# A change to a kernel

A Trainium2 kernel in raw Bass. Each change is traced through the code before it is run; then its result is given, and at the end why.

## The inputs

From the reference program:

~~~python
D_MODEL = 1024
BATCH = 1
SEQ = 512
DEPTH = 2
D_NSA = 512
D_LRU = 512
D_CONV = 512
D_MIX = D_NSA + D_LRU + D_CONV
HEAD_DIM = 64
N_HEADS = D_NSA // HEAD_DIM
N_KV = 2
N_REP = N_HEADS // N_KV
KV_W = N_KV * HEAD_DIM
L_CMP = 32
S_CMP = 16
CMP_HIDDEN = 256
L_SLC = 64
K_SEL = 16
WINDOW = 512
Q_BLOCK = 128
N_BRANCH = 3
ROPE_THETA = 10000.0
LRU_BLOCKS = 8
LRU_BLOCK_W = D_LRU // LRU_BLOCKS
LRU_CONV = 4
LRU_C = 8.0
CONV_K = 31
EPS = 1e-6
NEG = -1e30
FORCE = 1e4
COL_SIZES = (D_NSA, KV_W, KV_W, KV_W, KV_W, KV_W, KV_W, N_HEADS * N_BRANCH,
             D_NSA, D_LRU, D_LRU, D_CONV, D_CONV, D_CONV)
N_IN = D_NSA * 2 + KV_W * 6 + N_HEADS * N_BRANCH + D_LRU * 2 + D_CONV * 3
GRID_W = 64
MEM_LEN = 256
NEG_2 = -1e30
A_HEADS = 8
A_KV_HEADS = 2
B_HEADS = 8
B_KV_HEADS = 2
B_WINDOW = 128
C_HEADS = 8
C_Q_RANK = 256
C_KV_RANK = 128
C_NOPE = 64
C_ROPE = 32
C_V = 64
D_HEADS = 8
D_WIN_R = 8
D_WIN_C = 16
X_HEADS = 4
X_HEAD_DIM = 128
IN_AB = sum(AB_SIZES)
def setup_inputs(seed=0):
    out = dict(first_inputs(seed))
    for name, value in second_inputs(seed + 1).items():
        if name != "x":
            out[name + "_2"] = value
    return out
def setup_inputs(seed=0):
    import zlib
    import numpy as np
    out = dict(_drawn_inputs(seed))
    spreads = {}
    factors = {'norm_g': 3.485,
     'b_gate': 8.0,
     'cmp_pos': 8.0,
     'lru_b_a': 8.0,
     'lru_b_i': 8.0,
     'conv_dw_b': 3.587,
     'conv_ln_g': 6.511,
     'conv_ln_b': 7.163,
     'g_mix_2': 3.475,
     'g_qa_2': 8.0,
     'g_ka_2': 8.0,
     'sink_b_2': 64.0,
     'g_cq_2': 8.0,
     'g_ckv_2': 8.0,
     'rpb_d_2': 6.407,
     'g_xq_2': 7.287,
     'g_mem_2': 4.42}
    for name, (base, spread) in spreads.items():
        noise = np.random.default_rng([zlib.crc32(name.encode()), seed]).standard_normal(out[name].shape)
        drawn = base * np.exp(spread * noise) if base else spread * noise
        out[name] = __import__('jax').numpy.asarray(drawn.astype(out[name].dtype))
    for name, factor in factors.items():
        out[name] = (out[name] * factor).astype(out[name].dtype)
    return out
~~~

## The kernel

This version passes the check below. Parts that the changes do not touch are left out, as marked.

~~~python
from contextlib import ExitStack
import numpy as np
import concourse.bass as bass
from concourse import mybir
F32 = mybir.dt.float32
F32R = mybir.dt.float32r
I32 = mybir.dt.int32
ALU = mybir.AluOpType
ACT = mybir.ActivationFunctionType
AX = mybir.AxisListType
P = 128
T = 512
NT = T // P
D = 1024
DC = D // P
LAYERS = 2
HD = 64
N_CMP = 31
CMP_PAD = 32
L_CMP = 32
S_CMP = 16
CONV_K = 31
LRU_K = 4
FF = 2816
FC = FF // P
FH = FC // 2
MEM = 256
EPS = 1e-6
NEG = -1e30
GRID = 64
CUT = 4
SLOT = CUT * P
RAW_RING = 7
SPLIT_RING = 4
POOL_OUT = (5, 6)
TURN_LAG = 2
VALUE_LAG = 3
OUT_LAG = 7
LN_TILES = 44
NORM_LAG = 3
LOW_LAG = 2
# ... lines 42 to 50 stand in the diff
COLS = dict(zip(
    ("q", "k_c", "v_c", "k_s", "v_s", "k_w", "v_w", "g", "z_nsa", "u_lru", "z_lru", "glu_a", "glu_b", "z_conv"),
    np.cumsum([0, 512, 128, 128, 128, 128, 128, 128, 24, 512, 512, 512, 512, 512]).tolist()))
LATENT_ORDER = (("uq", 0), ("uq", 1), ("qc", 0), ("kc", 0), ("vc", 0), ("qc", 1), ("qc", 2), ("kc", 1), ("vc", 1), ("qc", 3), ("kc", 2),
                ("vc", 2), ("kc", 3), ("vc", 3))
HEAD_KINDS = ("q", "z_nsa", "qn", "qr")
class Strip:
    def __init__(self, part, kind, idx, weight, layer, col, chunks, operand, width=P, cols=T, twice=False, stat=None):
        self.part, self.kind, self.idx, self.weight, self.layer = part, kind, idx, weight, layer
        self.col, self.width, self.chunks, self.operand, self.cols = col, width, chunks, operand, cols
        self.twice, self.stat = twice, stat
        self.whole = kind in ("cmp1", "cmp2")
        self.columns = np.arange(col, col + width)
        if kind in HEAD_KINDS:
            first = col - P * idx + HD * idx
            self.columns = np.concatenate([np.arange(first, first + HD), np.arange(first + 4 * HD, first + 5 * HD)])
class Piece:
    def __init__(self, at, k, m, w, strip):
        self.at, self.k, self.m, self.w, self.strip = at, k, m, w, strip
        self.whole = strip.whole
        self.pool = not self.whole and not (strip.part[0] in ("XK", "XV") and k)
def plan():
    strips = []
    def add(*a, **k):
        strips.append(Strip(*a, **k))
    for l in range(LAYERS):
        for c in range(4):
            for kind in ("z_lru", "u_lru", "glu_b", "glu_a", "z_conv"):
                add(("A", l), kind, c, "w_in", l, COLS[kind] + P * c, DC, ("h1", l))
        b = [("k_c", 0), ("v_c", 0), ("q", 0), ("q", 1), ("c", 0, 0), ("q", 2), ("c", 0, 1), ("q", 3), ("d", 0), ("k_s", 0),
             ("c", 1, 0), ("v_s", 0), ("c", 1, 1), ("k_w", 0), ("d", 1), ("v_w", 0), ("g", 0),
             ("z_nsa", 0), ("z_nsa", 1), ("z_nsa", 2), ("z_nsa", 3)]
        for kind, *i in b:
            if kind == "c":
                add(("B", l), "cmp1", tuple(i), "cmp_w1", (l, i[0]), P * i[1], 16, ("cmp", l, i[0]), cols=2 * N_CMP)
            elif kind == "d":
                add(("B", l), "cmp2", i[0], "cmp_w2", (l, i[0]), 0, 2, ("hid", l, i[0]), width=HD, cols=2 * N_CMP, twice=True)
# ... lines 88 to 93 left out
    for l in range(LAYERS):
# ... lines 95 to 120 left out
        for c in range(4):
            add(("XK", l), "xk", c, "w_xkv_2", l, P * c, DC, ("mem", l), cols=MEM)
        for c in range(4):
            add(("XV", l), "xv", c, "w_xkv_2", l, 512 + P * c, DC, ("mem", l), cols=MEM)
        for c in range(4):
            add(("XQ", l), "xq", c, "w_xq_2", l, P * c, DC, ("h3", l))
# ... lines 127 to 136 left out
    at, pieces = 0, []
# ... lines 138 to 146 left out
def part_range(strips, part):
    ns = [s.n for s in strips if s.part == part]
    return range(ns[0], ns[-1] + 1)
# ... lines 150 to 174 left out
def build(nc, stream, x_in, mem_in, pos_in, par_in, const_in, extra_in, lruw_in, bias_in, out, counts):
    STRIPS, PIECES, _ = plan()
    new = {}
    first_pass = counts is None
    with ExitStack() as ctx:
# ... lines 180 to 186 left out
        def mark(topic, key=None, by=1):
            seen = new.setdefault(topic, {})
            seen["#"] = seen.get("#", 0) + by
            assert key is None or key not in seen, (topic, key)
            if key is not None:
                seen[key] = seen["#"]
            return sem(topic), by
        def after(topic, key=None):
            if key is None:
                return sem(topic), new[topic]["#"]
            if first_pass:
                return sem(topic), 1
            return sem(topic), counts[topic][key]
# ... lines 200 to 230 left out
        LAST_GATE = {l: part_range(STRIPS, ("B", l))[-1] for l in range(LAYERS)}
        def run_of(part):
            rng = part_range(STRIPS, part)
            return rng[:-1] if part[0] == "B" else rng
        def strip_bank(n):
            return bank[2 if n == 2 else 0 if n in LAST_GATE.values() else n % 2]
        bank = [ctx.enter_context(nc.psum_tensor(f"bank{i}", [P, T], F32)) for i in range(8)]
# ... lines 238 to 274 left out
        def tiles(part):
            kind = part[0]
            out = []
            def qk(hi, lo, chunk, rows, cols):
                return hi[rows, chunk, cols], lo[rows, chunk, cols]
            if kind == "NSA":
# ... lines 281 to 298 left out
            elif kind == "AB2":
# ... lines 300 to 303 left out
            elif kind in ("A2", "B2", "C2", "D2"):
                for j in range(4):
                    for i in range(NT):
                        for r in range(2):
# ... lines 308 to 311 left out
                            if kind in ("A2", "B2"):
# ... lines 313 to 315 left out
                                if kind == "B2":
                                    lo, hi = max(0, i - 1), min(NT, i + 2)
                                    ks = slice(P * lo, P * hi)
                                    a = P * (lo - i + 1)
                                    mask = extra("band")[:, a:a + P * (hi - lo)]
                                    sink = PR("sink", 0, h)
                                    yc = 4 + j
                            elif kind == "C2":
# ... lines 324 to 333 left out
                            if kind != "C2":
# ... lines 335 to 339 left out
            else:
                for pair in range(2):
                    for i in range(NT):
                        for r in range(2):
                            h = 2 * pair + r
                            qs = slice(P * i, P * i + P)
                            q = qk(side_hi, side_lo, h, slice(0, P), qs)
                            k = qk(side_hi, side_lo, 4 + pair, slice(0, P), slice(MEM * r, MEM * r + MEM))
                            out.append(dict(q=q, k=k, nk=MEM, mask=None, scale=P ** -0.5, sink=None, gate=None, cmp=False, r=r,
                                            pv=[vx[:, h, b, :] for b in range(MEM // P)], size=2, pos=r, width=P, start=True, stop=True,
                                            y=ybuf[:, 2 * pair:2 * pair + 2, qs], chunks=[2 * pair, 2 * pair + 1]))
# ... lines 351 to 367 left out
        raws, raw = [tmp(0), tmp(1), tmp(5), tmp(8)], [tmp(0), tmp(1)]
# ... lines 369 to 407 left out
        PROGRAM = [("tables",)]
        for l in range(LAYERS):
            PROGRAM += [("norm", ("h1", l), "norm_g", l), ("strips", ("A", l)), ("strips", ("B", l)), ("end",),
                        ("attend", ("NSA", l)), ("split", ("mix", l), (7,)), ("strips", ("PW", l))]
            if l == 1:
                PROGRAM += [("tables2", "2d")]
            PROGRAM += [("strips", ("OUT", l))]
        for l in range(LAYERS):
            if l == 0:
                PROGRAM += [("norm", ("h2", l), "g_mix", l), ("tables2", "1d"), ("strips", ("AB", 0)), ("end",), ("mem", l),
                            ("attend", ("AB2", 0))]
            else:
                PROGRAM += [("norm", ("h2", l), "g_mix", l)]
                PROGRAM += [("strips", ("DN", 0)), ("end",), ("attend", ("D2", 0)),
                            ("strips", ("C", 0)), ("end",), ("mem", l), ("attend", ("C2", 0))]
            PROGRAM += [("split", ("mix2", l), (7,)), ("strips", ("OUT2", l)), ("strips", ("XK", l)), ("strips", ("XV", l)),
                        ("strips", ("XQ", l)), ("end",), ("attend", ("X2", l)),
                        ("split", ("mix3", l), (2, 3)), ("strips", ("XO", l)), ("norm", ("h4", l), "g_ffn", l)]
            for half in range(2):
                PROGRAM += [("strips", ("FF", l, half)), ("strips", ("DOWN", l, half))]
                if (l, half) == (0, 0):
                    PROGRAM += [("tables2", "c")]
        PROGRAM += [("final",)]
        FACTOR = {}
        for l in range(LAYERS):
            FACTOR.update({("A", l): ("h1", l), ("AB", 0) if l == 0 else ("DN", 0): ("h2", l), ("OUT2", l): ("mem", l),
                           ("XQ", l): ("h3", l), ("FF", l, 0): ("h4", l)})
        FACTOR_STRIP = {}
        for part, name in FACTOR.items():
            rng = part_range(STRIPS, part)
            if part[0] == "OUT2":
                FACTOR_STRIP[name] = (rng[6], 0), (rng[7], 0), rng[6]
            elif part[0] == "XQ":
                FACTOR_STRIP[name] = (rng[0] - 1, 0), (rng[0], 6), rng[0]
            elif part == ("A", 0):
                FACTOR_STRIP[name] = (rng[2], 0), (rng[2], 5), rng[0]
            else:
                FACTOR_STRIP[name] = (rng[0], 7), (rng[1], 4), rng[0]
        SOURCE = {}
        for s in STRIPS:
            if s.stat is not None:
                SOURCE.setdefault(s.stat, {})[s.idx] = s.n
        def op_free(name, c):
            kind, l = name
            if name in (("h1", 1), ("h2", 0)):
                i = 0 if kind == "h1" else 1
                return STRIPS[part_range(STRIPS, ("OUT", i))[-1]].pieces[0] if c < 4 else last_of(part_range(STRIPS, ("PW", i))[-1])
            if name == ("h2", 1):
                return last_of(part_range(STRIPS, ("FF", 0, 1))[-1])
            if kind == "h3":
                return STRIPS[part_range(STRIPS, ("OUT2", l))[-1]].pieces[c // 4]
            if kind == "h4":
                return last_of(part_range(STRIPS, ("XQ" if c < 4 else "XO", l))[-1])
# ... lines 461 to 465 left out
        for l in range(LAYERS):
            for part in ("XK", "XV"):
                for n in part_range(STRIPS, (part, l)):
# ... lines 469 to 472 left out
        DEFER = {PROGRAM[i][1] for i in range(len(PROGRAM) - 1) if PROGRAM[i][0] == "strips" and PROGRAM[i + 1][0] == "norm"
                 and PROGRAM[i][1][0] in ("OUT", "XO", "DOWN")}
        BEFORE_ATTENTION = {PROGRAM[i][1] for i in range(len(PROGRAM) - 1) if PROGRAM[i][0] == "strips" and PROGRAM[i + 1][0] == "end"
                            and PROGRAM[i][1][0] != "PW"}
        FOLLOWS = {}
        for i, step in enumerate(PROGRAM):
            if step[0] == "attend":
                FOLLOWS[step[1]] = next(part_range(STRIPS, st[1])[0] for st in PROGRAM[i:] if st[0] == "strips")
        DRAIN = {"NSA": ((), (), (0, 0), (0, 0, 1, 1, 1, 1)),
                 "AB2": ((0, 0), (0, 0, 0), (0, 1, 1), (1, 1, 1, 1, 0, 1)),
                 "C2": ((0, 0), (0, 0, 0), (0, 1, 1), (1, 1, 1, 1, 0, 1)),
                 "D2": ((0,), (0,), (1,), (1,)),
                 "X2": ((), (), (), (0, 0, 1, 1))}
# ... lines 486 to 490 left out
        for step in PROGRAM:
            if step[0] == "attend":
                ts = tiles(step[1])
                family = {"NSA": ("mix", step[1][1]), "X2": ("mix3", step[1][1]), "AB2": ("mix2", 0)}.get(step[1][0], ("mix2", 1))
                for t in ts:
                    t["a"], t["g"] = at_tile, at_group
                    banks = SCORES if step[1][0] == "NSA" and at_tile - ts[0]["a"] < LN_TILES else SCORES + (0,)
                    t["bank"] = banks[(at_tile - ts[0]["a"]) % len(banks)]
                    t["held"] = held.get(t["bank"])
                    held[t["bank"]] = at_tile
# ... lines 501 to 507 left out
        for i, step in enumerate(PROGRAM):
            if step[0] == "end":
                PROGRAM[i] = ("end", ENDS)
# ... lines 511 to 529 left out
        def extras(part):
# ... lines 531 to 534 left out
            if kind == "NSA":
# ... lines 536 to 552 left out
            elif kind == "AB2":
                for k in range(7):
                    at(64 if k == 6 else 16 * (k // 2 + 1) + 8 + k % 2, "split", ("mix2", 0), k)
            elif kind == "D2":
# ... lines 557 to 560 left out
            elif kind == "C2":
# ... lines 562 to 564 left out
            elif kind == "X2":
# ... lines 566 to 591 left out
        def RAW(n):
            return raws[n % 4] if STRIPS[n].part[0] == "AB" else raw[n % 2]
# ... lines 594 to 601 left out
        def first_strip(name):
            return next(s.n for s in STRIPS if s.operand == name)
# ... lines 604 to 635 left out
        def cmp_strip(l, kv, c):
            return next(s.n for s in STRIPS if s.part == ("B", l) and s.kind == "cmp1" and s.idx == (kv, c))
        def taken(n):
            return after("latent_raw" if STRIPS[n].kind == "vc" else "strip_taken", n)
        sp8n, sp16n = small[:, 56:64], small[:, 184:192]
        def stages(n, rng, *after_strip):
            for i, stage in enumerate(after_strip):
                if n - 1 - i >= rng[0]:
                    stage(n - 1 - i)
        def flush(rng, *after_strip):
            for n in range(rng[-1] + 1, rng[-1] + 1 + len(after_strip)):
                for i, stage in enumerate(after_strip):
                    if rng[0] <= n - 1 - i <= rng[-1]:
# ... lines 649 to 651 left out
        def _(sp):
# ... lines 653 to 669 left out
            def swap_rows(n):
                u = STRIPS[n].units[0]
                sp.wait_ge(*after("head_normed" if STRIPS[n].kind in ("qn", "kn") else "strip_taken", n))
                if UNITS[u - 2][0] is None:
# ... lines 674 to 679 left out
            rng = part_range(STRIPS, ("AB", 0))
            for u in range(len(UNITS)):
                for s in STRIPS[rng[0]:rng[-1] + 1]:
                    if u in s.units:
                        m = s.n + 2 if s.kind in ("qn", "kn") else s.n
                        swaps.setdefault(min(last_of(m) + 10, last_of(rng[-1]) + 8), []).append(s.n)
# ... lines 686 to 694 left out
        def _(pe):
# ... lines 696 to 699 left out
            def warm(dst, count):
                for _ in range(count):
                    pe.matmul(bank[dst][:, :], ident, C("causal"), start=True, stop=True)
# ... lines 703 to 724 left out
            def strip(n, fresh, between, held=None):
                s = STRIPS[n]
                if held is not None:
                    pe.wait_ge(*after("maxed", held))
                if n > 2:
                    pe.wait_ge(*taken(n - 1 if n in LAST_GATE.values() else n - 2))
                dst = strip_bank(n)[0:s.out, 0:s.cols]
                for p in s.pieces:
# ... lines 733 to 737 left out
                    for k in range(k0, k0 + m):
# ... lines 739 to 746 left out
                        cols = slice((k - k0) * w, (k - k0) * w + w)
                        if s.whole:
                            ins = pe.matmul(dst, w_raw[:, p % RAW_RING, cols], whole_operand(s.operand, k), start=(k == 0), stop=(k == s.chunks - 1))
                        else:
                            j = SLOT_OF[p]
                            ins = three(dst, (w_hi[:, j, cols], w_lo[:, j, cols]), operand(s.operand, k), k == 0, k == s.chunks - 1)
# ... lines 753 to 755 left out
            def side(n):
# ... lines 757 to 760 left out
                if s.n in TURNS:
                    src, _ = turn_src(s)
                    if s.kind == "v" and s.idx == 1:
                        warm(7, 2)
                    pe.wait_ge(*taken(n))
                    if s.turn >= 2:
                        pe.wait_ge(*after("v_stored", s.turn - 2))
                    for b in range(s.cols // P):
# ... lines 769 to 782 left out
            def rotate(n):
                s = STRIPS[n]
                for u in s.units:
                    rot, _ = UNITS[u]
                    if rot is None:
# ... lines 788 to 809 left out
                    pe.wait_ge(*after("lru_conv", (l, c)))
                    if c == 0:
                        pe.wait_ge(*after("lruw_in", l))
                    else:
                        pe.wait_ge(*after("lru_out", (l, c - 1)))
                    pe.matmul(gate_r, lruw[:, c, :], xc, start=True, stop=True)
                    pe.matmul(gate_i, lruw[:, 4 + c, :], xc, start=True, stop=True).then_inc(*mark("lru_mm", (l, c)))
                if not ends_norm(s):
                    return
                w, _, _, r, _ = head_sums(n)
                pe.wait_ge(*after("head_factor", n))
                if s.kind in ("ckv", "qn"):
                    pe.wait_ge(*after("head_used", n - 1))
                for i in range(NT):
                    for e in range(w):
                        f = r[:, w * i + e:w * i + e + 1].to_broadcast([P, P // w])
                        ins = pe.matmul(bank[6][P // w * e:P // w * e + P // w, P * i:P * i + P], f, ident, start=True, stop=True)
                ins.then_inc(*mark("head_spread", n))
            begun = {}
            def drain(part, steps):
                first = FOLLOWS[part]
                for r in steps:
                    n = first + r
                    if n not in begun:
                        held = [t["a"] for t in ATT[part] if t["bank"] == n % 2]
                        begun[n] = strip(n, True, {}, held[-1])
                    next(begun[n])
            def attend(part):
                ts, between = ATT[part], extras(part)
                steps = DRAIN[part[0]]
                def scores(pair):
                    for t in pair:
                        if t["held"] is not None:
# ... lines 843 to 848 stand in the diff
                        for b in range(NT):
                            for x, y in ((0, 0), (0, 1), (1, 0)):
                                for t in pair:
                                    dst = score_bank(t)[:, CMP_PAD * b:CMP_PAD * b + CMP_PAD]
                                    ins = pe.matmul(dst, t["q"][b][x], t["k"][y], start=(x + y == 0), stop=(x == 1))
                                    if x == 1 and b == NT - 1:
                                        ins.then_inc(*mark("scores", t["a"]))
                        return
                    if part[0] == "C2":
                        for x, y in ((0, 0), (0, 1), (1, 0)):
                            for t in pair:
                                pe.matmul(score_bank(t), t["q"][x], t["k"][y], start=(x + y == 0), stop=False)
                        for x, y in ((0, 0), (0, 1), (1, 0)):
                            for t in pair:
                                ins = pe.matmul(score_bank(t), t["more"][0][x], t["more"][1][y], start=False, stop=(x == 1))
                                if x == 1:
                                    ins.then_inc(*mark("scores", t["a"]))
                        return
                    for x, y in ((0, 0), (0, 1), (1, 0)):
                        for t in pair:
                            ins = pe.matmul(score_bank(t), t["q"][x], t["k"][y], start=(x + y == 0), stop=(x == 1))
                            if x == 1:
                                ins.then_inc(*mark("scores", t["a"]))
                def turn(t):
                    a = t["a"]
                    if a >= 2:
                        pe.wait_ge(*after("probs_copied", a - 2))
                    warm(4 + a % 2, WARM_TURN[part[0]].get(a - ts[0]["a"], 0))
                    pe.wait_ge(*after("probs", a))
                    for b in range(1 if t["cmp"] else len(t["pv"])):
                        ins = pe.transpose(bank[4 + a % 2][:, P * b:P * b + P], E[a % E_RING][:, P * b:P * b + P], ident)
                    ins.then_inc(*mark("probs_turned", a))
                def value(t, b):
# ... lines 882 to 892 left out
                def values(pair):
                    for t in pair:
# ... lines 895 to 897 left out
                    blocks = range(len(pair[0]["pv"]))
                    if pair[0]["width"] == HD:
                        for b in blocks:
                            for t in pair:
                                value(t, b)
                    else:
                        for t in pair:
                            for b in blocks:
                                value(t, b)
                pairs = [ts[i:i + 2] for i in range(0, len(ts), 2)]
                for i in range(len(ts) + OUT_LAG + 1):
                    if i % 2 == 0:
                        s = i // 2
                        if s < len(pairs):
                            scores(pairs[s])
                        if part[0] == "NSA" and s < 3:
                            for _ in range(GATE_CHUNKS[s + 1]):
                                next(begun[LAST_GATE[part[1]]])
                        if len(pairs) <= s < len(pairs) + 3:
                            drain(part, steps[s - len(pairs)])
                        if TURN_LAG <= s < len(pairs) + TURN_LAG:
                            for t in pairs[s - TURN_LAG]:
                                turn(t)
                        if VALUE_LAG <= s < len(pairs) + VALUE_LAG:
                            values(pairs[s - VALUE_LAG])
                    for stage in between.get(i, ()):
                        extra_stage(*stage)
                drain(part, steps[3])
            def extra_stage(kind, l, c=None):
                if kind in ("ln_sum", "ln_var"):
                    if kind == "ln_sum":
                        pe.wait_ge(*taken(LAST_GATE[l]))
                    pe.wait_ge(*after("ln_added" if kind == "ln_sum" else "ln_squares", l))
                    for i in range(NT):
                        ins = pe.matmul(bank[0][:, i:i + 1], u_conv[:, 0, PAD + P * i:PAD + P * i + P], C("ones")[:, 0:1], start=True, stop=True)
                    ins.then_inc(*mark(kind, l))
                elif kind in ("ln_spread", "ln_spread_factor"):
                    pe.wait_ge(*after("ln_mean" if kind == "ln_spread" else "ln_factor", l))
                    f = LN_MEAN if kind == "ln_spread" else LN_R
                    for i in range(NT):
                        ins = pe.matmul(bank[0][:, P * i:P * i + P], f[:, i:i + 1].to_broadcast([P, P]), ident, start=True, stop=True)
# ... lines 939 to 954 stand in the diff
                pe.matmul(bank[7][:, :], par[:, 0:P], par[:, 0:T], start=True, stop=True)
            for at, step in enumerate(PROGRAM):
                kind = step[0]
                if kind == "strips":
                    rng = run_of(step[1])
                    for n in rng:
                        between = {}
                        for name, ((n1, k1), (n2, k2), _) in FACTOR_STRIP.items():
                            if n == n1:
                                between[k1] = lambda name=name: factor_sum(name)
                            if n == n2:
                                between[k2] = lambda name=name: factor_spread(name)
                        if step[1] == ("AB", 0) and n == rng[2]:
                            between[0] = first_spread
                        if step[1] == ("AB", 0) and n == rng[1]:
                            warm(4, 1)
                        for _ in begun.pop(n, None) or strip(n, STRIPS[n].operand not in seen, between):
                            pass
                        seen.add(STRIPS[n].operand)
                        stages(n, rng, side, late)
                    flush(rng, side, late)
# ... lines 976 to 982 stand in the diff
        @block.scalar
        def _(act):
            state = {"split": 0}
            def split_to(p_end):
                while state["split"] <= min(p_end, len(PIECES) - 1):
                    p = state["split"]
                    state["split"] += 1
                    if PIECES[p].whole:
                        continue
                    m, w, j = PIECES[p].m, PIECES[p].w, SLOT_OF[p]
                    act.wait_ge(*after(f"weights_in{p % RAW_RING}", p))
                    if BEFORE_IN_SLOT[p] is not None:
                        act.wait_ge(*after("weights_used", BEFORE_IN_SLOT[p]))
                    act.activation(w_hi[:, j, 0:m * w], w_raw[:, p % RAW_RING, 0:m * w], ACT.Copy
                                   ).then_inc(*mark("weights_high", p))
            def high(name, k, src, scale=1.0):
                act.activation(operand(name, k)[0], src, ACT.Copy, scale=scale).then_inc(*mark("operand_high", (name, k)))
            def square(name, c, src):
                buf, total, nt, _, _, _, _ = sums_of(name)
                if c >= 3:
                    act.wait_ge(*after("squares_added", (name, c - 2)))
                act.activation(total if c == 0 else buf[c % 2], src, ACT.Square).then_inc(*mark("squares", (name, c)))
            def norm(name, g, l, last):
                if name == ("h1", 0):
                    for c in range(DC):
                        act.wait_ge(*after(f"x_in{c}", c))
                        high(name, c, x_t[:, c, :], PR(g, l, c))
                else:
                    rest = left_over(name)
                    ahead = rest[:2] if name[0] == "h4" else rest
                    for c in ahead:
                        high_of(name, c)
                    evac(part_range(STRIPS, last)[-1])
# ... lines 1016 to 1021 left out
            def high_of(name, c):
                if op_free(name, c) is not None:
# ... lines 1024 to 1039 left out
            def evac(n):
# ... lines 1041 to 1064 left out
                elif k == "resid" and s.stat is not None:
# ... lines 1066 to 1084 left out
                elif k in ("qd", "kd", "xq", "xk"):
                    act.wait_ge(*after("strip_taken", n))
                    hi, _ = direct(s)
                    act.activation(hi, raw[n % 2][:, 0:s.cols], ACT.Copy).then_inc(*mark("direct_high", n))
# ... lines 1089 to 1121 left out
            def later(n):
# ... lines 1123 to 1149 left out
            def attend(part):
                ts, between = ATT[part], extras(part)
                def exps(t):
# ... lines 1153 to 1161 left out
                    m = MX(a) if t["sink"] is None else NM(a)
                    total, sinks = sums(t)
                    act.activation(e, e, ACT.Exp, bias=m, scale=-1.0, accum_out=total).then_inc(*mark("exps", a))
                    if t["sink"] is not None:
# ... lines 1166 to 1182 left out
            def extra_stage(kind, l, c=None):
# ... lines 1184 to 1187 left out
                elif kind == "bias_load":
                    act.wait_ge(*after("maxed", ATT["D2", 0][8 * l + 7]["a"]))
# ... lines 1190 to 1200 left out
            def split(name, k):
                g = Y_GROUP.get((name, mixed_chunk(name, k)))
                if g is not None:
# ... lines 1204 to 1212 left out
            def act_end(k):
                act.drain().then_inc(*mark("part_ended_act", ("A", k)))
                act.wait_ge(*after("part_ended_pe", ("P", k)))
                act.wait_ge(*after("part_ended", ("D", k)))
            act.wait_ge(*after("par_in", 0))
            for at, step in enumerate(PROGRAM):
# ... lines 1219 to 1223 left out
                elif kind == "norm":
# ... lines 1225 to 1227 left out
                    norm(step[1], step[2], l, PROGRAM[at - 1][1] if PROGRAM[at - 1][0] == "strips" else None)
# ... lines 1229 to 1241 left out
                elif kind == "strips":
                    rng = run_of(step[1])
                    most = last_of(part_range(STRIPS, step[1])[-1]) if step[1] in BEFORE_ATTENTION else len(PIECES)
                    for n in rng:
                        split_to(min(last_of(n + 1), most))
                        if step[1] in FACTOR and n == FACTOR_STRIP[FACTOR[step[1]]][2]:
                            if step[1] == ("A", 0):
# ... lines 1249 to 1254 left out
                        if step[1] in DEFER and n == rng[-1]:
                            break
                        split_to(min(last_of(n + 2), last_of(n) + SPLIT_RING, most))
                        if step[1] in (("DOWN", 1, 1), ("OUT", 1)) and n == rng[2]:
# ... lines 1259 to 1262 left out
                        stages(n, rng, side, late, later)
                        if step[1] == ("A", 0) and n == rng[0] + 6:
                            sines()
                    else:
                        flush(rng, side, late, later)
                elif kind == "attend":
                    attend(step[1])
# ... lines 1270 to 1280 left out
        def _(dve):
            state = {"split": 0}
            def settle(ins):
                ins.then_inc(*mark("dve_step"))
                dve.wait_ge(*after("dve_step"))
            def split_to(p_end):
                while state["split"] <= min(p_end, len(PIECES) - 1):
# ... lines 1288 to 1293 left out
                    dve.tensor_tensor(w_lo[:, j, 0:n], w_raw[:, p % RAW_RING, 0:n], w_hi[:, j, 0:n].bitcast(F32), ALU.subtract
                                      ).then_inc(*mark("weights_split", p))
            def low(name, k, src, gain=None):
                hi, lo = operand(name, k)
                dve.wait_ge(*after("operand_high", (name, k)))
                if gain is None:
                    ins = dve.tensor_tensor(lo, src, hi.bitcast(F32), ALU.subtract)
                else:
                    ins = dve.scalar_tensor_tensor(out=lo, in0=src, scalar=gain, in1=hi.bitcast(F32), op0=ALU.mult, op1=ALU.subtract)
# ... lines 1303 to 1311 left out
            def norm(name, g, l, last):
# ... lines 1313 to 1319 left out
                n = part_range(STRIPS, last)[-1]
# ... lines 1321 to 1330 left out
            def factor(name):
# ... lines 1332 to 1334 left out
                if name == ("h2", 0):
# ... lines 1336 to 1338 left out
                    settle(dve.tensor_scalar(v1, bank[7][:, at1:at1 + nt], 1.0 / D, EPS, ALU.mult, ALU.add))
                    settle(dve.tensor_scalar(r, bank[7][:, at1:at1 + nt], EPS / D, EPS * EPS, ALU.mult, ALU.add))
                    dve.scalar_tensor_tensor(out=v, in0=bank[7][:, at:at + nt], scalar=1.0 / D, in1=r, op0=ALU.mult, op1=ALU.add
# ... lines 1342 to 1346 left out
                else:
                    dve.tensor_scalar(v, bank[7][:, at:at + nt], 1.0 / D, EPS, ALU.mult, ALU.add).then_inc(*mark("mean_square", name))
# ... lines 1349 to 1356 left out
            def scaled(n, dst, rows=P, factor=None):
                s = STRIPS[n]
                f = rstd if factor is None else factor
                return dve.tensor_tensor(dst, strip_bank(n)[0:rows, 0:s.cols], f[0:rows, 0:s.cols], ALU.mult)
            def evac(n):
# ... lines 1362 to 1393 left out
                    scaled(n, RAW(n)).then_inc(*mark("strip_taken", n))
                elif k == "uq":
                    dve.wait_ge(*after("latent_raw", n))
                    dve.tensor_tensor(rr2[s.idx], src[:, :], cos_t[:, :], ALU.mult).then_inc(*mark("strip_taken", n))
                elif k in ("v_s", "v_w", "v", "vd"):
                    scaled(n, turn_src(s)[0]).then_inc(*mark("strip_taken", n))
                elif k == "v_c":
                    scaled(n, vcb).then_inc(*mark("strip_taken", n))
                elif k == "g":
                    scaled(n, gsb, 24).then_inc(*mark("strip_taken", n))
                elif k in ("qn", "kn", "cq", "ckv"):
                    scaled(n, HN(n)).then_inc(*mark("strip_taken", n))
                elif k == "cmp1":
                    dve.tensor_copy(hid[:, s.idx[1], :], src[:, 0:62]).then_inc(*mark("strip_taken", n))
                elif k == "cmp2":
                    l = s.layer[0]
                    if s.idx == 0:
                        dve.tensor_copy(kcr, src[:, 0:62]).then_inc(*mark("strip_taken", n))
                        dve.wait_ge(*after("kc_high", l))
                        z = small[:, 48:50]
                        dve.memset(z, 0.0)
                        settle(dve.tensor_tensor(kc_lo[:, :, 0:N_CMP], kcr.rearrange("p (g n) -> p g n", g=2),
                                                 kc_hi[:, :, 0:N_CMP].bitcast(F32), ALU.subtract))
                        dve.tensor_copy(kc_hi[:, :, N_CMP], z)
                        settle(dve.tensor_copy(kc_lo[:, :, N_CMP], z))
                    else:
                        dve.tensor_copy(vcr, src[:, 0:62]).then_inc(*mark("strip_taken", n))
                elif k == "pw2":
                    c = 8 + s.idx
                    dve.tensor_tensor(ybuf[:, c, :], src[:, :], ybuf[:, c, :], ALU.mult).then_inc(*mark("strip_taken", n))
                elif k == "resid":
                    dve.tensor_tensor(x_t[:, s.idx, :], src[:, :], x_t[:, s.idx, :], ALU.add).then_inc(*mark("strip_taken", n))
                elif k in ("qd", "kd", "xq", "xk"):
                    f = mstd if k == "xk" else None
# ... lines 1428 to 1434 stand in the diff
                    hi, lo = latent(k, s.idx)
                    dve.wait_ge(*after("direct_high", n))
                    dve.tensor_tensor(lo, src[:, :], hi.bitcast(F32), ALU.subtract).then_inc(*mark("strip_taken", n))
                elif k == "gate":
                    scaled(n, gbuf[s.idx % 2]).then_inc(*mark("strip_taken", n))
                elif k == "up":
                    scaled(n, upb).then_inc(*mark("strip_taken", n))
                    dve.wait_ge(*after("strip_taken", n))
                    dve.wait_ge(*after("gate_silu", n - 1))
                    dve.tensor_tensor(actf, upb, gbuf[s.idx % 2], ALU.mult).then_inc(*mark("act_in", n))
                    dve.wait_ge(*after("act_in", n))
                    low(("act",) + s.part[1:], s.idx, actf)
                else:
                    raise KeyError(k)
            def head_factor(n):
                w, size, v, r, t = head_sums(n)
                dve.wait_ge(*after("head_sum", n))
                dve.tensor_scalar(v, bank[2][:, 0:NT * w], 1.0 / size, EPS, ALU.mult, ALU.add).then_inc(*mark("head_mean", n))
                dve.wait_ge(*after("head_root", n))
                settle(dve.reciprocal(r, r))
                settle(dve.tensor_tensor(t, r, r, ALU.mult))
                settle(dve.tensor_tensor(t, t, v, ALU.mult))
                settle(dve.tensor_scalar(t, t, -0.5, 1.5, ALU.mult, ALU.add))
                dve.tensor_tensor(r, r, t, ALU.mult).then_inc(*mark("head_factor", n))
            def head_norm(n):
                s = STRIPS[n]
                dve.wait_ge(*after("head_spread", n))
                if s.kind in ("qn", "kn"):
                    g, v = PR("g_qa" if s.kind == "qn" else "g_ka"), HN(n)
                    dve.scalar_tensor_tensor(out=v, in0=v, scalar=g, in1=bank[6][:, :], op0=ALU.mult, op1=ALU.mult).then_inc(*mark("head_normed", n))
                    dve.wait_ge(*after("head_normed", n))
                else:
                    for c in range(2 if s.kind == "cq" else 1):
                        g = PR("g_cq", 0, c) if s.kind == "cq" else PR("g_ckv")
# ... lines 1469 to 1474 left out
            def side(n):
# ... lines 1476 to 1488 left out
                if s.kind == "resid" and s.stat is not None:
# ... lines 1490 to 1495 left out
                if n in TURNS:
# ... lines 1497 to 1499 left out
                    if heads is None:
# ... lines 1501 to 1524 left out
            def rope(n):
                s = STRIPS[n]
                for u in s.units:
                    dst = UNITS[u][1]
                    src, swap = RAW(n), UNITS[u][0] is None
# ... lines 1530 to 1533 left out
                    if table is not None:
# ... lines 1535 to 1547 left out
                    if isinstance(dst, int):
                        dve.wait_ge(*after("roped_high", u))
                        settle(dve.tensor_tensor(side_lo[:, dst, :], rr, side_hi[:, dst, :].bitcast(F32), ALU.subtract))
                    elif dst == "cmp":
                        cmp_blocks(s.layer, 0)
            def later(n):
                s = STRIPS[n]
                if s.kind == "uq":
                    hi, lo = latent("rope", s.idx)
                    dve.wait_ge(*after("roped_high", s.units[0]))
                    settle(dve.tensor_tensor(lo, rr2[s.idx], hi.bitcast(F32), ALU.subtract))
# ... lines 1559 to 1594 left out
            def attend(part):
                ts, between = ATT[part], extras(part)
                def maxed(t):
# ... lines 1598 to 1602 left out
                    if t["cmp"]:
                        dve.tensor_tensor(e, x, t["mask"], ALU.add).then_inc(*mark("maxed", a))
                        if t["r"] == 1:
# ... lines 1606 to 1609 left out
                            dve.tensor_tensor(rows, rows, tops.unsqueeze(3).to_broadcast([P, 2, NT, CMP_PAD]), ALU.subtract
                                              ).then_inc(*mark("cmp_shifted", a))
                        return
                    if t["mask"] is not None:
# ... lines 1614 to 1616 left out
                    if t["sink"] is None:
# ... lines 1618 to 1621 left out
                def normed(pair):
                    t, a = pair[0], pair[1]["a"]
                    total, sinks = pair_sums(t)
                    if t["sink"] is not None:
# ... lines 1626 to 1629 left out
                    if t["cmp"]:
# ... lines 1631 to 1633 left out
                        for r in range(2):
                            ins = dve.tensor_tensor(parts[:, r, :], parts[:, r, :], pair[r]["gate"], ALU.mult)
# ... lines 1636 to 1641 left out
                    for r, t in enumerate(pair):
                        e = E[t["a"] % E_RING][:, 0:t["nk"]]
                        if t["gate"] is not None:
# ... lines 1645 to 1648 left out
                def output(t):
                    g, w = t["g"], t["width"]
                    dve.wait_ge(*after("values", t["a"]))
                    o = bank[6 + g % 2][:, 0:T if t["gate"] is not None else P if w == HD else 2 * P]
                    if t["gate"] is not None:
# ... lines 1654 to 1674 left out
            def extra_stage(kind, l, c=None):
# ... lines 1676 to 1685 left out
                elif kind == "ln_centre":
                    dve.wait_ge(*after("ln_spread", l))
                    dve.tensor_tensor(acc[:, c, :], acc[:, c, :], bank[0][:, :], ALU.subtract).then_inc(*mark("ln_centred", (l, c)))
# ... lines 1689 to 1702 left out
            def dve_end(k):
                dve.drain().then_inc(*mark("part_ended", ("D", k)))
                dve.wait_ge(*after("part_ended_pe", ("P", k)))
                dve.wait_ge(*after("part_ended_act", ("A", k)))
            def taps(part, i):
                if part[0] in TAPS:
                    before = 0 if part[0] == "A" else sum(TAPS["A"])
# ... lines 1710 to 1714 left out
                for t in range(a, b):
                    c, j = t // CONV_K, t % CONV_K
                    w = PR("dw_w", l, CONV_K * c + j)
                    run = bank[2][:, :]
                    if t == 4 * CONV_K - 1:
                        dve.scalar_tensor_tensor(out=acc[:, c, :], in0=u_conv[:, c, j:j + T], scalar=w, in1=run,
                                                 op0=ALU.mult, op1=ALU.add).then_inc(*mark("conv_taps", l))
                        dve.wait_ge(*after("conv_taps", l))
                    elif j == 0:
                        settle(dve.tensor_scalar(run, u_conv[:, c, 0:T], w, PR("dw_b", l, c), ALU.mult, ALU.add))
                    else:
                        settle(dve.scalar_tensor_tensor(out=acc[:, c, :] if j == CONV_K - 1 else run, in0=u_conv[:, c, j:j + T], scalar=w,
                                                        in1=run, op0=ALU.mult, op1=ALU.add))
            def tables():
# ... lines 1729 to 1735 left out
                settle(dve.tensor_scalar(k, k, magic, None, ALU.subtract))
# ... lines 1737 to 1763 left out
            for at, step in enumerate(PROGRAM):
# ... lines 1765 to 1768 left out
                elif kind == "norm":
                    l = step[3]
                    norm(step[1], step[2], l, PROGRAM[at - 1][1] if PROGRAM[at - 1][0] == "strips" else None)
# ... lines 1772 to 1776 left out
                elif kind == "strips":
                    rng = run_of(step[1])
                    most = last_of(part_range(STRIPS, step[1])[-1]) if step[1] in BEFORE_ATTENTION else len(PIECES)
                    for n in rng:
# ... lines 1781 to 1785 left out
                        if step[1] in DEFER and n == rng[-1]:
# ... lines 1787 to 1794 left out
                        stages(n, rng, side, late, later, last)
                        if step[1] == ("A", 0) and n == rng[0] + 6:
                            tables()
                        taps(step[1], n - rng[0])
                        if step[1] == ("AB", 0) and 2 <= n - rng[0] < 6:
                            dve.wait_ge(*after("first_spread", 0))
                            for c in (2 * (n - rng[0]) - 4, 2 * (n - rng[0]) - 3):
                                settle(dve.tensor_tensor(x_t[:, c, :], x_t[:, c, :], bank[5][:, :], ALU.mult))
                    else:
                        flush(rng, side, late, later, last)
                elif kind == "attend":
                    attend(step[1])
# ... lines 1807 to 1820 left out
        def _(pool):
            def settle(ins):
                ins.then_inc(*mark("pool_step"))
                pool.wait_ge(*after("pool_step"))
# ... lines 1825 to 1835 left out
            def layer_norm(l):
                pool.wait_ge(*after("conv_taps", l))
# ... lines 1838 to 1849 left out
            def rope_keys():
                krope = next(s for s in STRIPS if s.kind == "krope")
                pool.wait_ge(*after("roped", krope.units[0]))
                pool.wait_ge(*after("scores", ATT["D2", 0][-1]["a"]))
                hi, lo = latent("rope", 2)
                settle(pool.tensor_copy(hi, krb))
                pool.tensor_tensor(lo, krb, hi.bitcast(F32), ALU.subtract).then_inc(*mark("rope_keys", 0))
            ends = {part_range(STRIPS, ("B", l))[-1]: l for l in range(LAYERS)}
            keys = part_range(STRIPS, ("C", 0))[-1]
            for p, q in enumerate(PIECES):
                if q.pool:
                    n, j = q.m * q.w, SLOT_OF[p]
                    pool.wait_ge(*after("weights_high", p))
                    pool.tensor_tensor(w_lo[:, j, 0:n], w_raw[:, p % RAW_RING, 0:n], w_hi[:, j, 0:n].bitcast(F32), ALU.subtract
# ... lines 1864 to 1933 left out
def pack_params(a):
    def cols(v):
# ... lines 1936 to 1938 left out
        at, w = PARAM_AT[(name, l)]
        out[:v.shape[0], at:at + w] = v
    for l in range(LAYERS):
        for name, src in (("norm_g", "norm_g"), ("lru_conv_b", "lru_conv_b"), ("lru_b_a", "lru_b_a"), ("lru_b_i", "lru_b_i"),
                          ("dw_b", "conv_dw_b"), ("ln_g", "conv_ln_g"), ("ln_b", "conv_ln_b"), ("g_mix", "g_mix_2"),
                          ("g_xq", "g_xq_2"), ("g_mem", "g_mem_2"), ("g_ffn", "g_ffn_2"), ("lru_lam", "lru_lam")):
            put(name, l, cols(a[src][l]))
# ... lines 1946 to 1954 left out
    put("g_cq", 0, cols(a["g_cq_2"][0]))
    put("g_ckv", 0, cols(a["g_ckv_2"][0]))
    put("g_final", 0, cols(a["g_final_2"]))
    put("final_g", 0, cols(a["final_g"]))
# ... lines 1959 to 1977 left out
def kernel(**inputs):
# ... lines 1979 to 1987 left out
    def program(counts):
        nc = bacc.Bacc("TRN2", target_bir_lowering=False, num_devices=1)
        args = [nc.dram_tensor("in_" + k, v.shape, mybir.dt.from_np(v.dtype), kind="ExternalInput").ap() for k, v in arrays.items()]
        args.append(nc.dram_tensor("out_y", (D, T), F32, kind="ExternalOutput").ap())
# ... lines 1992 to 1996 left out
~~~

## The check

Each version is built for the chip and then run in the instruction-level simulator with its race detector on. The run must end, and the outputs must be finite and agree with the reference within bounds. A version can fail by a data race, a semaphore race, a deadlock, NaN or inf, wrong values, a read of memory that it has not written, or a refusal by the build. The simulator fills memory that was never written with NaN and refuses most reads of bytes that still belong to an earlier tile.

## Change 1, to the kernel above

~~~diff
--- before.py
+++ after.py
@@ -42,9 +42,9 @@
 E_RING = 6
 PT_RING = 4
 SCORES = (1, 2, 3)
-GATE_CHUNKS = (4, 1, 1, 2)
-WARM_END = {"NSA": 0, "AB2": 2, "D2": 1, "C2": 1, "X2": 2}
-WARM_TURN = {"NSA": {18: 1, 30: 3, 71: 2}, "AB2": {0: 1}, "D2": {0: 2}, "C2": {0: 2}, "X2": {0: 2}}
+GATE_CHUNKS = (3, 1, 1, 3)
+WARM_END = {"NSA": 0, "AB2": 1, "D2": 0, "C2": 0, "X2": 0}
+WARM_TURN = {"NSA": {18: 1, 30: 3, 71: 2}, "AB2": {0: 2}, "D2": {0: 3}, "C2": {0: 3}, "X2": {0: 3}}
 SUMS = 24
 TAPS = {"A": [0, 0, 0, 6, 5] + 3 * [1, 2, 6, 8, 4],
         "B": [1, 0, 4, 3, 0, 5, 0, 0, 0, 2, 0, 6, 2, 6, 0, 3, 3, 5, 6, 4, 0]}
@@ -843,6 +843,8 @@
                             pe.wait_ge(*after("maxed", t["held"]))
                         if part[0] == "NSA" and t["a"] == ts[LN_TILES]["a"]:
                             pe.wait_ge(*after("ln_scaled", (part[1], 3)))
+                    if part[0] == "X2" and pair is pairs[4]:
+                        pe.wait_ge(*after("direct_low", part_range(STRIPS, ("XQ", part[1]))[-1]))
                     if part[0] == "C2" and pair is pairs[0]:
                         pe.wait_ge(*after("rope_keys", 0))
                     if pair[0]["cmp"]:
@@ -939,16 +941,17 @@
                     ins.then_inc(*mark(kind, l))
             def rope_src(s):
                 return RAW(s.n)
-            def pe_end(k, part):
+            def pe_end(k, part, run):
                 pe.drain().then_inc(*mark("part_ended_pe", ("P", k)))
-                warm(7, WARM_END[part[0]])
                 if part[0] == "NSA":
+                    pe.wait_ge(*after("conv_taps", part[1]))
                     gate = LAST_GATE[part[1]]
                     begun[gate] = strip(gate, False, {})
                     for _ in range(GATE_CHUNKS[0]):
                         next(begun[gate])
-                pe.wait_ge(*after("part_ended_act", ("A", k)))
-                pe.wait_ge(*after("part_ended", ("D", k)))
+                warm(7, WARM_END[part[0]])
+                for n in run[-2:]:
+                    pe.wait_ge(*taken(n))
             seen = set()
             pe.wait_ge(*after("par_in", 0))
             for _ in range(3):
@@ -976,7 +979,7 @@
                 elif kind == "attend":
                     attend(step[1])
                 elif kind == "end":
-                    pe_end(step[1], next(later[1] for later in PROGRAM[at:] if later[0] == "attend"))
+                    pe_end(step[1], next(later[1] for later in PROGRAM[at:] if later[0] == "attend"), rng)
                 elif kind == "final":
                     factor_sum(("final", 0))
                     factor_spread(("final", 0))
@@ -1428,7 +1431,8 @@
                     scaled(n, raw[n % 2][:, 0:s.cols], P, f).then_inc(*mark("strip_taken", n))
                     dve.wait_ge(*after("direct_high", n))
                     hi, lo = direct(s)
-                    settle(dve.tensor_tensor(lo, raw[n % 2][:, 0:s.cols], hi.bitcast(F32), ALU.subtract))
+                    dve.tensor_tensor(lo, raw[n % 2][:, 0:s.cols], hi.bitcast(F32), ALU.subtract).then_inc(*mark("direct_low", n))
+                    dve.wait_ge(*after("direct_low", n))
                 elif k == "xv":
                     scaled(n, XV(s.idx), P, mstd).then_inc(*mark("strip_taken", n))
                 elif k in ("qc", "kc"):
~~~

### Trace

1. Diff, in order.
- `GATE_CHUNKS` goes from (4,1,1,2) to (3,1,1,3). It controls steps of the LAST_GATE strip generator in bank 0.
- `WARM_END` shrinks (AB2 2 to 1; D2, C2, X2 to 0), in bank 7. `WARM_TURN` at tile 0 gains one for AB2, D2, C2 and X2, in bank 4.
- `scores` gains a PE wait on `direct_low` for the last XQ strip before X2 `pairs[4]`.
- `pe_end` takes `run`, gains a `conv_taps` wait for NSA, moves `warm`, and replaces the waits for the ACT and DVE ends by `taken(n)` for `run[-2:]`.
- The caller passes `rng`.
- DVE `evac` for qd, kd, xq, xk replaces `settle` by topic `direct_low`, keyed by n.

2. Gate chunks. Both tuples sum to 8. `pe_end` does `GATE_CHUNKS[0]` = 3 steps. In `attend`, s = 0, 1, 2 do 1, 1, 3 steps. The generator receives 8 advances, as before, and DC is 8. Closed by the equal total; only the placement moves.

3. The `rng` argument. In the PE loop `rng = run_of(step[1])` is set at each "strips" step, and each ("end",) in PROGRAM directly follows one: B, AB, DN, C, XQ. For B, `rng[:-1]` drops LAST_GATE, so `run[-2:]` is z_nsa 1 and 2. For XQ it is xq 2 and 3. For C it is kc 3 and vc 3, if C ends with LATENT_ORDER. `taken` gives `strip_taken`, or `latent_raw` for vc, both existing topics. Names and keys resolve.

4. `direct_low`. DVE does `.then_inc(*mark("direct_low", n))` then `dve.wait_ge(*after("direct_low", n))`. n is unique per strip, so the key assertion in `mark` holds. The count grows only from DVE in program order. On the second pass `counts["direct_low"][n]` exists because the first pass recorded it, so PE, written before DVE, can look it up. The DVE still waits for its own write, so no same-engine read is loosened. One producer means no mixed increments.

5. Deadlock? PE increments `part_ended_pe` through its drain before any new wait. ACT and DVE ends wait for that and for each other, never for a later PE act. `taken` of the last run strips is raised in `evac`, before `dve_end`. For B, taps in indices 0 to 19 must finish: A sums 6+5+3·21 = 74, B sums 50, and 124 = 4·31, with index 20 being 0. So `conv_taps` fires at the tap call of the last run strip, before `dve_end`. The X2 wait at pair 4 names xq 3, whose `direct_low` also precedes `dve_end`. No cycle appears.

6. How far can PE now run ahead? ACT and DVE enter attention only after both have drained. Outside NSA, banks rotate over (1,2,3,0). Pairs 0 and 1 use tiles 0 to 3 and are held only by earlier attention's tiles. Pair 2 holds tile 4 on bank 1, so PE waits `maxed` of tile 0, which DVE makes after `dve_end`, itself after `part_ended_act`. So only pairs 0 and 1 are exposed. In NSA the banks of the first 44 tiles are (1,2,3): tile 3 already holds on tile 0. PE writes no SBUF, so the exposed things are operand reads and banks 0 to 3 and 7.

7. Does the extra warm into bank 4 collide with a tail reader? `turn` for tile 0 comes at s = TURN_LAG = 2, after `scores(pairs[2])`, which has waited `maxed` of tile 0. By step 6 both engines had drained. It closes there. Values into banks 6 and 7 come later still, at s = 3.

8. Bank 7 warm. Only AB2 has one, count 1, and it stood ahead of the waits before the edit too. Bank 7 there is read by `factor`, whose result feeds the factor spread of the early AB strips; the `scaled` evacuations of the last strips follow that on DVE. For NSA the count is 0, so the `warm` move matters to nothing.

9. NSA, bank 2. The taps use `run = bank[2][:, :]` on DVE. Previously `part_ended` covered it; now would a score in bank 2 meet the last tap? The final tap reads `run` and increments `conv_taps`, and PE waits it before the gate strip. The Trainium skill says two engines on one bank and quadrant collide, reads included, so this wait is needed, and it is present. Banks 0 and 1: gate strip waits `taken(n - 1)`, and `run[-2:]` covers z_nsa 1 and 2. NSA's first tiles are narrow `cmp` tiles if the list starts there, with keys `kc_hi`/`kc_lo`; the DVE `settle`s `kc_lo` in the cmp2 evacuation, index 8 of B, far before z_nsa 2 is taken. q strips are at indices 2 to 7, also many stages earlier.

10. X2 operands. Pairs 0 to 3 use h = 0, 1, hence q chunks 0, 1 and key chunk 4. The `strip_taken` of xq 3 follows, in the DVE's order, `dve.wait_ge(*after("direct_low", n))` of xq 2, and each lo followed `direct_high` from ACT. So both halves of chunks 0 and 1 have landed, and the XK halves earlier. Pairs 4 to 7 need chunks 2 and 3; the new wait covers chunk 3's lo, and step 6 already orders it through `maxed`. Value operands are reached after `probs`.

11. C2. qc and kc give `strip_taken` on the very `tensor_tensor` that writes lo, after `direct_high`. Pair 0 needs chunk 0 of each, early in LATENT_ORDER; kc 3 taken follows. The rope query lo is settled in `later` for uq 0 and 1, the first two strips, three strips on. Rope keys: PE waits `rope_keys` at pair 0, raised by the pool instruction that writes the last half; the preceding copy is settled. vc 3 leaves its bank to ACT, and `taken` names `latent_raw`.

12. D2 and AB2. For D2, `direct_low` of chunk 0 precedes the last `strip_taken` unless qd 0 or kd 0 is the very last strip; the DN order is left out. For AB2, rope runs in later DVE stages: `settle(dve.tensor_tensor(side_lo[:, dst, :], rr, ...))`. Pairs 0 and 1 carry no printed wait for those. If the strips of the first heads and their key stand at least five from the end, `strip_taken` of the last covers them; AB order and the first AB2 tiles are not printed, so no fault is established.

13. Bank leftovers in those tails: head sums in bank 2 are read in `head_factor`, and PE's spread waits `head_factor` before going on, so PE order covers bank 2. The bank of V turns and rotations is in unprinted lines; bank 3 stays open.

14. Weighing. No printed line shows a fault. The riskiest new access is score writes into bank 2 in NSA against the last tap, closed by `pe.wait_ge(*after("conv_taps", part[1]))`. The residual risk is a race in the AB2 or DN tail: late rope halves or a turn bank read under tiles 0 to 3. A pass is forecast, with a data race as the alternative.

Verdict before the run: it passes the check (chance of passing: 70 in 100).

### Result

The version passed the check.

## Why change 1 passed

A near version failed with a data race:

~~~text
PsumBankConflict: PSUM bank conflict (core 0): PE WRITE(bank2) and the earlier DVE WRITE(bank2) both use PSUM bank 2, partitions 0-31, and nothing orders them: the earlier instruction is DVE instruction #301 and engine PE is only synchronized with DVE instructions through #300.
[cut]
~~~

From that version to this one:

~~~diff
--- before.py
+++ after.py
@@ -945,4 +945,5 @@
                 pe.drain().then_inc(*mark("part_ended_pe", ("P", k)))
                 if part[0] == "NSA":
+                    pe.wait_ge(*after("conv_taps", part[1]))
                     gate = LAST_GATE[part[1]]
                     begun[gate] = strip(gate, False, {})
~~~

The easiest place to break was bank 2 at the end of part B. The old `pe_end` waited on `part_ended`, which DVE raises only after draining, so every tap was covered. The new one waits `taken(n)` for `run[-2:]`, which is z_nsa 1 and 2.

On DVE, `taps(step[1], n - rng[0])` comes after those evacuations. Index 19 still runs 4 of the 124 taps, and all but the last write `run = bank[2][:, :]`. With `SCORES = (1, 2, 3)`, NSA's second tile writes bank 2 from PE.

`pe.wait_ge(*after("conv_taps", part[1]))` closes this: only the final tap, which reads `run`, raises that count, and each earlier tap is settled first.

The near version lacks just that line. Its message has a PE write and DVE instruction #301 both on bank 2, with PE synchronized only through #300. Likely #300 is the last evacuation, #301 a following tap, and the PE write a score; the message does not name the pair.

The deciding rule is on the Trainium skill's PSUM page: two engines must not access one bank and quadrant at once, and the hardware does not arbitrate. The message applies the same rule. No chip was run.

The trace in hindsight. Step 9 decided it: it asked whether a score in bank 2 could meet the last tap now that PE no longer waits `part_ended`, and named the `conv_taps` wait as the guard, which the near version's failure without that line bears out. Recounted: 74 and 50 taps make 124, and the chunk tuples each sum to 8. Steps 12 and 13 rested on left-out lines for the DN and AB orders and for the bank of turns and rotations. The pass settles for the simulator that no race was met there; the printed lines alone still do not show why.

To carry over. When a wait on a whole engine's drain is replaced by waits on particular evacuations, list what that engine issues after the last of them, and check that each remaining PSUM bank access is covered by a wait before the other engine writes that bank.
